# A change to a kernel

A Trainium2 kernel in raw Bass. Each change is traced through the code before it is run; then its result is given, and at the end why.

## The inputs

From the reference program:

~~~python
D_MODEL = 2048
BATCH = 1
SEQ = 256
DEPTH = 1
N_MIXERS = 2
N_META = 16
CONV_WIDTH = 31
HEAD_DIM = 64
N_HEADS = D_MODEL // HEAD_DIM
N_KV_HEADS = N_HEADS // 8
GROUP = N_HEADS // N_KV_HEADS
WINDOW = 128
BLOCK = 128
N_BUCKETS = 32
MAX_DISTANCE = 128
D_FF = ((8 * D_MODEL + 3 * 256 - 1) // (3 * 256)) * 256
QKV_WIDTH = (N_HEADS + 2 * N_KV_HEADS) * HEAD_DIM
RMS_EPS = 1e-6
LN_EPS = 1e-5
NEG_INF = -1e30
CHUNK = 64
CONV_WIDTH_2 = 1024
CONV_K = 3
SGU_WIDTH = 1024
SGU_HEADS = 8
SGU_HEAD_DIM = SGU_WIDTH // SGU_HEADS
SGU_BLOCK = 128
N_BRANCH = 2
IN_COLS = 3 * CONV_WIDTH_2 + 2 * SGU_WIDTH + N_BRANCH * D_MODEL
N_GROUPS = 4
EXPERTS_PER_GROUP = 4
N_EXPERTS = N_GROUPS * EXPERTS_PER_GROUP
TOP_K_INNER = 2
D_EXPERT = D_MODEL // 4
EPS = 1e-6
_drawn_inputs = setup_inputs
def setup_inputs(seed=0):
    out = dict(first_inputs(seed))
    for name, value in second_inputs(seed + 1).items():
        if name != "x":
            out[name + "_2"] = value
    return out
def setup_inputs(seed=0):
    import zlib
    import numpy as np
    out = dict(_drawn_inputs(seed))
    spreads = {}
    factors = {'norm_ffn_post': 3.191,
     'norm_mix_g_2': 3.529,
     'sgu_ln_g_2': 8.0,
     'sgu_ln_b_2': 29.941,
     'sgu_b_s_2': 6.987,
     'norm_ffn_g_2': 4.716,
     'b_router_group_2': 4.571,
     'b_router_expert_2': 64.0,
     'norm_final_g_2': 7.892}
    for name, (base, spread) in spreads.items():
        noise = np.random.default_rng([zlib.crc32(name.encode()), seed]).standard_normal(out[name].shape)
        drawn = base * np.exp(spread * noise) if base else spread * noise
        out[name] = jnp.asarray(drawn.astype(out[name].dtype))
    for name, factor in factors.items():
        out[name] = (out[name] * factor).astype(out[name].dtype)
    return out
~~~

## The kernel

This version passes the check below. Parts that the changes do not touch are left out, as marked.

~~~python
from contextlib import ExitStack, contextmanager
import concourse.bass as bass
from concourse import mybir
ALU = mybir.AluOpType
ACT = mybir.ActivationFunctionType
AX_X = mybir.AxisListType.X
F32 = mybir.dt.float32
F32R = mybir.dt.float32r
BF16 = mybir.dt.bfloat16
I32 = mybir.dt.int32
P = 128
PANEL = 2048
RING = 4
BANK = 512
ds = bass.ds
class Tally:
    def __init__(self, sem):
        self.sem, self.base, self.k = sem, 0, 0
    def mark(self, instruction):
        instruction.then_inc(self.sem, 1)
        self.k += 1
    def wait(self, eng, back=0):
        eng.wait_ge(self.sem, self.base + (self.k - back))
@contextmanager
def rounds(eng, count, *counted):
    before = [t.k for t, _ in counted]
# ... lines 27 to 41 left out
):
    D = x.shape[2]
    T = x.shape[1]
# ... lines 45 to 47 left out
    TOK = T // P
    NC = D // BANK
# ... lines 50 to 54 left out
    CW = conv_w_2.shape[2]
    CT = CW // P
    SW = sgu_ln_g_2.shape[1]
# ... lines 58 to 60 left out
    GROUPS = w_router_group_2.shape[2]
    EXPERTS = w_exp_gate_2.shape[1]
    PER = EXPERTS // GROUPS
    DE = w_exp_gate_2.shape[3]
    ET = DE // P
# ... lines 66 to 69 left out
    A = 0
    B = A + 2 * KT
# ... lines 72 to 79 left out
    G = UP + 2 * CT
    MOE = G + KT
    JOB = 3 * PER * ET
# ... lines 83 to 88 left out
    with ctx:
# ... lines 90 to 92 left out
        def sem(name):
            return ctx.enter_context(nc.semaphore(name))
# ... lines 95 to 99 left out
        raw = sb("raw", [P, RING, PANEL])
        whi = sb("whi", [P, 2, PANEL], F32R)
        wlo = sb("wlo", [P, 2, PANEL], F32R)
        xT = sb("xT", [P, KT * 2 * TM], F32R)
        h = sb("h", [P, TOK, D])
        tmp = sb("tmp", [P, TOK, D])
        gB = sb("gB", [P, D])
# ... lines 107 to 114 left out
        st = sb("st", [P, 96])
# ... lines 116 to 118 left out
        ps = ctx.enter_context(nc.psum_tensor("ps", [P, 8, BANK], F32))
# ... lines 120 to 130 left out
        UT = 2 * KT
# ... lines 132 to 148 left out
        hT, hT_last = (moe_r[:, hT_at + b * 2 * ET * P:hT_at + (b + 1) * 2 * ET * P].rearrange("p (o k c) -> p o k c", o=2, k=ET)
                       for b in range(2))
        iota = moe_f[:, 0:P]
        tok_rows = tmp[:, 0, :]
# ... lines 153 to 155 left out
        V_DW = P
# ... lines 157 to 159 left out
        SSQ, SS, RT, RS, MV, BN, SLOTW = 0, 8, 12, 16, 20, 24, 48
# ... lines 161 to 164 left out
        hi_ready = sem("hi_ready")
        lo_pool = sem("lo_pool")
        lo_ready = sem("lo_ready")
        mm_done = sem("mm_done")
# ... lines 169 to 174 left out
        gain_in = sem("gain_in")
# ... lines 176 to 181 left out
        ssq_ready = sem("ssq_ready")
# ... lines 183 to 185 left out
        xn_ready = sem("xn_ready")
# ... lines 187 to 244 left out
        rows_ready = sem("rows_ready")
        rows_turned = sem("rows_turned")
        xg_hi = sem("xg_hi")
        xg_lo = sem("xg_lo")
        sig_g = sem("sig_g")
        gsl_ready = sem("gsl_ready")
        hid_e = sem("hid_e")
# ... lines 252 to 263 stand in the diff
        w_exp_g = w_exp_gate_2.rearrange("l e d f -> (l e d) f")
        w_exp_u = w_exp_up_2.rearrange("l e d f -> (l e d) f")
        w_exp_d = w_exp_down_2.rearrange("l e f d -> (l e f) d")
        block = ctx.enter_context(nc.Block())
        @block.sync
        def _(sp):
            def panel(n, s, src, rows, first=False):
                slot = s % RING
                if not first:
                    if isinstance(n, int) and n + s - RING < B:
                        sp.wait_ge(lo_pool, n + s - RING + 1)
                    else:
                        sp.wait_ge(lo_ready, n + (s - RING - B + 1))
                dst = raw[:, slot, :].rearrange("p (k c) -> p k c", c=rows)
                sp.dma_start(dst, src).then_inc(raw_in[slot], 16)
            def columns(w, c, width=P):
                return w[:, ds(c, width)].rearrange("(k p) n -> p k n", p=P)
            def rows_of(w, r):
                return w[ds(r, P), :].rearrange("(a p) n -> p a n", p=P)
            for t in range(TOK):
                sp.dma_start(h[:, t, :], x[0, t * P:(t + 1) * P, :]).then_inc(x_in[t], 16)
            for src, at in ((norm_mix_pre, V_PRE), (conv_b_in, V_BIN), (conv_b_dw, V_BDW), (conv_ln_g, V_LG),
                            (conv_ln_b, V_LB), (norm_ffn_pre, V_FPRE), (norm_mix_g_2, V_MIX2)):
                r = src.rearrange("a (k p) -> (a k) p", p=P)
                sp.dma_start(vst[at:at + r.shape[0], 0, :], r).then_inc(vec_in, 16)
            taps = conv_w_dw[0].rearrange("t (k p) -> (t k) p", p=P)
            for q in range(4):
                r = min(P, TAPS * KT - q * P)
                sp.dma_start(vst[0:r, 1 + q, :], taps[q * P:q * P + r, :]).then_inc(vec_in, 16)
            sp.dma_start(vst[0:3 * CT, 5, :], conv_w_2[0].rearrange("t (k p) -> (t k) p", p=P)).then_inc(vec_in, 16)
# ... lines 294 to 297 left out
            with sp.Fori(1, B // 4) as r:
                n = r * 4
                for s in range(4):
                    m, g = divmod(s, 2)
                    slot = s
                    sp.wait_ge(lo_pool, n + (s - RING + 1))
                    dst = raw[:, slot, :].rearrange("p (k c) -> p k c", c=P)
                    sp.dma_start(dst, columns(w_in, n * (P // 2) + (g * D + m * P))).then_inc(raw_in[slot], 16)
# ... lines 306 to 320 left out
            with sp.Fori(0, (8) // 4) as r:
                j = r * 4
                for s in range(4):
                    src = w_in_2[0, ds((j + s) * (2 * P), 2 * P), 3 * CW + SW:3 * CW + 2 * SW]
                    panel(j + ZV, s, src.rearrange("(k p) n -> p k n", p=P), SW)
            with sp.Fori(0, (2 * CT) // 4) as r:
                j = r * 4
                for s in range(4):
                    m, g = divmod(s, 2)
                    panel(j + CH, s, columns(w_in_2[0], j * (P // 2) + (m * P + (1 + g) * CW)), P)
            for first, col, count in ((BG, 0, CT), (U, 3 * CW, CT), (GT, 3 * CW + 2 * SW, 2 * KT)):
                with sp.Fori(0, (count) // 4) as r:
                    j = r * 4
                    for s in range(4):
                        panel(j + first, s, columns(w_in_2[0], (j + s) * P + col), P)
            with sp.Fori(0, (2 * CT) // 4) as r:
                j = r * 4
                for s in range(4):
                    m, g = divmod(s, 2)
                    w = (w_up_conv_2, w_up_sgu_2)[g][0]
                    panel(j + UP, s, columns(w, j * P + m * 2 * P, 2 * P), 2 * P)
            with sp.Fori(0, (KT) // 4) as r:
                j = r * 4
                for s in range(4):
# ... lines 345 to 352 stand in the diff
            def job(n, e0):
                expert_in(w_exp_g, n, 0, e0)
                expert_in(w_exp_u, n, 4, e0)
                with sp.Fori(0, PER - 1) as e:
                    expert_in(w_exp_g, n + e * 12, 8, e0 + e + 1)
                    expert_in(w_exp_u, n + e * 12, 12, e0 + e + 1)
                    expert_down(n + e * 12, 16, e0 + e)
                expert_down(n, JOB - 4, e0 + (PER - 1))
            with sp.Fori(0, GROUPS) as g:
                job(g * JOB + MOE, g * PER)
            sp.wait_ge(jobs_ready, 1)
            extra = nc.sync.value_load(sti[0:1, 0:1], min_val=GROUPS, max_val=GROUPS + 1)
            over = nc.sync.value_load(sti[0:1, 1:2], min_val=0, max_val=GROUPS - 1)
# ... lines 366 to 374 stand in the diff
            own.mark(pool.memset(ident[:, :], 0.0))
            pool.memset(ones[:, :], 1.0).then_inc(ones_ready, 1)
            pool.memset(zrow[:, :], 0.0).then_inc(ones_ready, 1)
            own.wait(pool)
            pool.affine_select(out=ident[:, :], in_=ident[:, :], compare_op=ALU.not_equal, fill=1.0, base=0,
                               pattern=[[-1, P]], channel_multiplier=1).then_inc(ident_ready, 1)
            pool.wait_ge(ssq_ready, 3)
            pool.memset(uext[:, :, 0:PAD], 0.0).then_inc(pad_ready, 1)
            with pool.Fori(0, KT // 2) as r:
                n = r * 4
                for s in range(4):
                    pool.wait_ge(hi_ready, n + (s + 1))
                    pool.tensor_tensor(wlo[:, s % 2, :], raw[:, s, :], whi[:, s % 2, :], ALU.subtract).then_inc(lo_pool, 1)
# ... lines 388 to 392 left out
            pool.dma_start(gB[0:1, :], conv_b_out).then_inc(gain_in, 16)
            pool.wait_ge(open_done, 1)
            pool.dma_start(gB[:, :], norm_mix_post.to_broadcast([P, D])).then_inc(gain_in, 16)
            pool.wait_ge(post_done, 8)
            pool.dma_start(gB[:, :], norm_ffn_post.to_broadcast([P, D])).then_inc(gain_in, 16)
            pool.wait_ge(post_done, 16)
            pool.dma_start(gB[:, 0:SW], sgu_ln_g_2.to_broadcast([P, SW])).then_inc(gain_in, 16)
            pool.dma_start(gB[:, SW:2 * SW], sgu_ln_b_2.to_broadcast([P, SW])).then_inc(gain_in, 16)
            pool.wait_ge(gain_in, 80)
            for t in range(TOK):
                pool.wait_ge(v_norm, t + 1)
                own.mark(pool.tensor_tensor(vbuf[:, t, :], vbuf[:, t, :], gB[:, 0:SW], ALU.mult))
                own.wait(pool)
                pool.tensor_tensor(vbuf[:, t, :], vbuf[:, t, :], gB[:, SW:2 * SW], ALU.add).then_inc(v_ready, 1)
            pool.wait_ge(v_ready, 2)
            pool.dma_start(gB[:, :], norm_ffn_g_2.to_broadcast([P, D])).then_inc(gain_in, 16)
# ... lines 409 to 414 left out
            pool.dma_start(gB[:, :], norm_final_g_2.rearrange("(a d) -> a d", a=1).to_broadcast([P, D])).then_inc(gain_in, 16)
            pool.wait_ge(spat_done, 1)
            own.mark(pool.memset(wsT[:, 0, :], 1.0))
            own.wait(pool)
            pool.affine_select(out=wsT[:, 0, :], in_=wsT[:, 0, :], compare_op=ALU.is_gt, fill=0.0, base=0,
                               pattern=[[1, P]], channel_multiplier=-1).then_inc(tri_ready, 1)
# ... lines 421 to 426 stand in the diff
            fn = nc.scalar.activation
            def hi(n, s):
                if not (isinstance(n, int) and n + s < 2):
                    a.wait_ge(mm_done, n + (s - 1))
                a.wait_ge(raw_in[s % RING], n * 4 + (16 * (s // RING) + 16))
                fn(whi[:, s % 2, :], raw[:, s % RING, :], ACT.Copy).then_inc(hi_ready, 1)
            def root(src, dst, scale, eps):
                fn(dst, src, ACT.Sqrt, bias=eps, scale=scale).then_inc(root_ready, 1)
            def warm(q):
                fn(st[:, WARM + q:WARM + q + 1], st[:, EPS_AT:EPS_AT + 1], ACT.Sqrt)
            def squares(src, t, rows_in=P):
                fn(tiles[0:rows_in, 8 * t:8 * t + 8, :].rearrange("p k c -> p (k c)"), src, ACT.Square,
                   accum_out=st[0:rows_in, SS + t:SS + t + 1]).then_inc(ssq_ready, 1)
            a.dma_start(gB[0:META, :], meta_tokens).then_inc(meta_in, 16)
            a.wait_ge(var_ready, 3)
            warm(2)
# ... lines 443 to 445 left out
            squares(gB[0:META, :], 2, META)
            a.wait_ge(x_in[1], 16)
            squares(h[:, 1, :], 1)
            a.wait_ge(ssq_ready, 3)
            root(st[:, SS:SS + 3], st[:, RT:RT + 3], 1.0 / D, st[:, EPS_AT:EPS_AT + 1])
            a.wait_ge(scale_ready, 1)
            fn(tmp[:, 0, :], h[:, 0, :], ACT.Copy, scale=st[:, RS:RS + 1]).then_inc(xn_ready, 1)
# ... lines 453 to 458 left out
            for k in range(KT):
                a.wait_ge(turned, k + 1)
                fn(xTA[:, k, 0:TM], ps[:, k % 4, 0:TM], ACT.Copy,
                   scale=vcol[:, V_PRE + k:V_PRE + k + 1]).then_inc(xhi_ready, 1)
            hi(0, 1)
            def a_group(g):
                for s in range(4):
# ... lines 466 to 469 left out
                    if s % 2:
                        fn(sgA[:, m, :], ps[:, 4 + s, 0:TM], ACT.Sigmoid,
                           bias=vcol[:, ds(g * 2 + (V_BIN + KT + m), 1)]).then_inc(sig_a, 1)
            def diagonals(g, count):
                a.wait_ge(pe_taps, g * 2 + 2)
                for m in range(2):
                    for q in range(count):
                        tap = TAPS - count + q
                        fn(diag[:, m * KT + q, :], ident[:, :], ACT.Copy,
                           scale=vcol[:, ds(g * 2 + (V_DW + tap * KT + m), 1)]).then_inc(diag_ready, 1)
# ... lines 480 to 485 left out
            for q in range(4):
                a.wait_ge(cent, q + 1)
                fn(tmp[:, q // 2, (q % 2) * 4 * T:(q % 2 + 1) * 4 * T],
                   cv[:, 4 * q:4 * q + 4, :].rearrange("p k c -> p (k c)"), ACT.Square).then_inc(sq_done, 1)
            a.wait_ge(ws_turned, 1)
            for b in range(2):
                fn(wsT[:, 4 * b:4 * b + 4, :].rearrange("p h i -> p (h i)"), ps[:, 2 + b, :], ACT.Copy).then_inc(ws_ready, 1)
            a.wait_ge(sums_done, 2)
            root(ps[:, 0, T:2 * T], rstdb, 1.0 / D, st[:, LN_EPS_AT:LN_EPS_AT + 1])
            def silu_tile(j, s):
                a.wait_ge(z_ready, j + (s + 1))
                a.wait_ge(u_ready, j + (s - 1 + 2))
                fn(sg[:, s % 2, :], xs[:, s % 2, :], ACT.Sigmoid).then_inc(zs_ready, 1)
            def split_act(src, step, s, panel, ready=None):
                if ready is not None:
                    a.wait_ge(ready[0], ready[1])
                if panel is not None:
                    a.wait_ge(mm_done, panel - 1)
                fn(act[:, s % 2, 0, :], src, ACT.Copy).then_inc(act_hi, 1)
# ... lines 505 to 526 left out
            def post(q, n):
                warm(q)
                for t in range(TOK):
                    if t == 0:
                        a.wait_ge(tok_done, q + 1)
                    else:
                        a.wait_ge(mm_done, n)
                    for c in range(NC):
                        b = t * NC + c
                        if b >= 3:
                            a.wait_ge(ssq_ready, 3 + 10 * q + b - 2)
                        fn(wk[:, (b % 3) * BANK:(b % 3 + 1) * BANK], ps[:, b, :], ACT.Square,
                           accum_out=st[:, SSQ + b:SSQ + b + 1]).then_inc(ssq_ready, 1)
# ... lines 540 to 552 left out
            def turn(count, gain, bank):
                for k in range(KT):
                    a.wait_ge(turned, KT * count + k + 1 + (k + 1) % 2)
                    b = bank + k // 2 % 4
                    fn(xT5[:, k, 0:T], ps[:, b, k % 2 * T:k % 2 * T + T], ACT.Copy,
                       scale=vcol[:, gain + k:gain + k + 1]).then_inc(xhi_ready, 1)
            post(0, C)
            turn(1, V_FPRE, 0)
            def half(f, s, bank):
                a.wait_ge(feat_free, f + (s + 4 - 1))
                fn(t1[:, s % 2, :], ps[:, bank, T:2 * T], ACT.Copy).then_inc(feat_half, 1)
            with a.Fori(0, FT // 2) as g:
                for s in range(4):
                    a.wait_ge(mm_done, g * 4 + (C + s + 1))
                    half(g * 4 + F_C, s, 4 + s)
                    hi(g * 4 + C, s + 2)
                    if s % 2:
                        a.wait_ge(feat_free, g * 4 + (F_C + s + 4))
                        a.wait_ge(hid_ready, g * 2 + (s // 2 + 2 - 1))
                        fn(sg[:, s // 2, :], xs[:, s // 2, :], ACT.Sigmoid).then_inc(sig_c, 1)
# ... lines 573 to 590 left out
            for b in range(4):
                fn(vscr[:, b * BANK:(b + 1) * BANK], ps[:, b, :], ACT.Square).then_inc(vsq, 1)
            for b in range(4):
                a.wait_ge(varg, b + 1)
                fn(vscr[:, b * BANK:(b + 1) * BANK], vscr[:, b * BANK:(b + 1) * BANK], ACT.Sigmoid).then_inc(vsig, 1)
            hi(CH, 2)
            for t in range(TOK):
                a.wait_ge(var_ready, 7 + t + 1)
                fn(st[:, RT + t:RT + t + 1], st[:, MV + 2 * t + 1:MV + 2 * t + 2], ACT.Sqrt, bias=st[:, EPS_AT:EPS_AT + 1]).then_inc(root_ready, 1)
            def halves(n0, f0, j, first=False):
                for s in range(4):
                    a.wait_ge(mm_done, j + (n0 + s + 1))
# ... lines 603 to 610 left out
            with a.Fori(0, (CT) // 4) as r:
                j = r * 4
                for s in range(4):
                    f = F_E + U - CH
                    a.wait_ge(mm_done, j + (U + s + 1))
# ... lines 616 to 618 left out
                    fn(sg[:, s % 2, :], xs[:, s % 2, :], ACT.Square).then_inc(usq, 1)
                    a.wait_ge(uarg, j + (s + 1))
                    fn(sg[:, s % 2, :], sg[:, s % 2, :], ACT.Sigmoid).then_inc(usig, 1)
            a.sem_inc(gate_ready, 2)
            def gt_group(j, last=False):
                for s in range(4):
                    f = F_E + GT - CH
                    a.wait_ge(mm_done, j + (GT + s + 1))
# ... lines 627 to 630 left out
                    fn(tile_of(tiles, j, s), xs[:, s % 2, :], ACT.Sigmoid).then_inc(gate_ready, 1)
# ... lines 632 to 634 left out
            a.wait_ge(mm_done, UP)
            for q in range(4):
                src = yc if q < 2 else tiles[:, UT:UT + CT, :]
# ... lines 638 to 640 left out
                fn(xT5[:, 4 * q:4 * q + 4, 0:T], src[:, k:k + 4, :], ACT.Copy).then_inc(pair_hi, 1)
                if q == 1:
                    hi(UP, 1)
            with a.Fori(0, (2 * CT) // 4) as r:
                j = r * 4
                for s in range(4):
                    a.wait_ge(mm_done, j + (UP + s + 1))
# ... lines 648 to 650 left out
            for s in range(2):
                a.wait_ge(fused_done, 1)
                fn(act[:, s, 0, :], tiles[:, s, :], ACT.Copy).then_inc(act_hi, 1)
# ... lines 654 to 662 left out
            warm(4)
            pre(23, 24)
            for t in range(TOK):
                a.wait_ge(xn_ready, 7 + t + 1)
                fn(tH[:, t, :], tmp[:, t, :], ACT.Copy).then_inc(thi_ready, 1)
            for q in range(8):
                a.wait_ge(tt_turned, q + 1)
                fn(tiles[:, 2 * q:2 * q + 2, :].rearrange("p k c -> p (k c)"), ps[:, q, :], ACT.Copy).then_inc(tt_ready, 1)
            a.wait_ge(r_shift, 1)
# ... lines 672 to 686 stand in the diff
            gathered(0, 0)
            for q in range(4):
                if q < 3:
                    gathered(0, q + 1)
                gathered_hi(0, q)
            a.wait_ge(r_shift, 2)
            fn(st[:, 80:88], st[:, 72:80], ACT.Exp).then_inc(r_exp, 1)
            a.wait_ge(jobs_ready, 1)
            jobs = nc.scalar.value_load(sti[0:1, 0:1], min_val=GROUPS, max_val=GROUPS + 1)
            with a.Fori(0, jobs) as jb:
                n = jb * JOB + MOE
                hi(n, 0)
                hi(n, 1)
                result_hi()
# ... lines 701 to 706 left out
                fn(SelT, ps[:, 3, 0:2 * P].rearrange("p (t c) -> p t c", t=TOK), ACT.Copy).then_inc(selT_ready, 1)
                fn(st[:, SLOTW:SLOTW + PER], ps[:, 3, 2 * P:2 * P + PER], ACT.Copy).then_inc(selT_ready, 1)
                def gate_up(n, s0, turn_at):
# ... lines 710 to 714 left out
                    hi(n, s0 + 7)
# ... lines 716 to 719 left out
                gate_up(n, JOB - 16, jb * PER + PER - 1)
                hi(n, JOB - 8)
                gathered(jb * 4 + 4, 0)
                hi(n, JOB - 7)
                gathered(jb * 4 + 4, 1)
                hi(n, JOB - 6)
                gathered_hi(jb * 4 + 4, 0)
                gathered(jb * 4 + 4, 2)
                hi(n, JOB - 5)
                turned_hi(jb * PER + PER, hT_last)
                gathered_hi(jb * 4 + 4, 1)
                hi(n, JOB - 4)
                gathered(jb * 4 + 4, 3)
                gathered_hi(jb * 4 + 4, 2)
                hi(n, JOB - 3)
# ... lines 735 to 747 stand in the diff
            V = nc.vector
            def lo(n, s):
                v.wait_ge(hi_ready, n + (s + 1))
                V.tensor_tensor(wlo[:, s % 2, :], raw[:, s % RING, :], whi[:, s % 2, :], ALU.subtract).then_inc(lo_ready, 1)
            def flat(x3):
                return x3.rearrange("p k c -> p (k c)")
            def tile_of(t, j, s):
                if isinstance(j, int):
                    return t[:, j + s, :]
                return t[:, ds(j + s, 1), :].rearrange("p a c -> p (a c)")
            V.memset(st[:, 0:EPS_AT], 0.0).then_inc(var_ready, 1)
            V.memset(st[:, EPS_AT:EPS_AT + 1], RMS_EPS).then_inc(var_ready, 1)
            V.memset(st[:, LN_EPS_AT:LN_EPS_AT + 1], LN_EPS).then_inc(var_ready, 1)
# ... lines 761 to 765 left out
            V.reciprocal(st[:, RS:RS + 3], st[:, RT:RT + 3]).then_inc(scale_ready, 1)
            v.wait_ge(scale_ready, 1)
            V.tensor_scalar(tmp[:, 1, :], h[:, 1, :], st[:, RS + 1:RS + 2], None, ALU.mult).then_inc(xn_ready, 1)
            V.tensor_scalar(gB[0:META, :], gB[0:META, :], st[0:META, RS + 2:RS + 3], None, ALU.mult).then_inc(xn_ready, 1)
# ... lines 770 to 774 left out
            v.sem_inc(glu_done, 2)
            v.wait_ge(pad_ready, 1)
            def glu(g, m):
                v.wait_ge(sig_a, g * 2 + (m + 1))
                V.scalar_tensor_tensor(out=uext[:, ds(g * 2 + m, 1), PAD:EXT].rearrange("p a c -> p (a c)"),
                                       in0=ps[:, 4 + 2 * m, 0:TM], scalar=vcol[:, ds(g * 2 + (V_BIN + m), 1)],
                                       in1=sgA[:, m, :], op0=ALU.add, op1=ALU.mult).then_inc(glu_done, 1)
            def conv_pair(g, taken, last=False):
                dsts = [cv[:, ds(g * 2 + m, 1), :].rearrange("p a c -> p (a c)") for m in range(2)]
                accs = [ps[:, 1, m * T:(m + 1) * T] for m in range(2)]
                for tap in range(TAPS - taken):
                    if tap == TAPS // 2 and not last:
                        glu(g + 1, 0)
                    for m in range(2):
                        src = uext[:, ds(g * 2 + m, 1), tap:tap + T].rearrange("p a c -> p (a c)")
# ... lines 790 to 793 left out
                        else:
                            own.wait(v, 1)
# ... lines 796 to 798 left out
                own.wait(v)
                for m in range(2):
                    v.wait_ge(pe_taps, g * 2 + (m + 1 + 2))
                    V.tensor_tensor(dsts[m], dsts[m], ps[:, 2 + m, 0:T], ALU.add).then_inc(conv_done, 1)
# ... lines 803 to 811 left out
            own.wait(v)
# ... lines 813 to 819 left out
            own.wait(v)
            v.sem_inc(u_ready, 2)
            def norm_tile(j, s):
# ... lines 823 to 826 left out
                own.wait(v)
                gcol = vcol[:, ds(j + (V_LG + s), 1)]
                bcol = vcol[:, ds(j + (V_LB + s), 1)]
                V.tensor_scalar(t, t, gcol, bcol, ALU.mult, ALU.add).then_inc(z_ready, 1)
# ... lines 831 to 834 left out
            def split_act(src, s, count):
                v.wait_ge(act_hi, count)
                V.tensor_tensor(act[:, s % 2, 1, :], src, act[:, s % 2, 0, :], ALU.subtract).then_inc(act_lo, 1)
# ... lines 838 to 857 left out
            def post(q, gain, n):
                v.wait_ge(gain_in, gain)
# ... lines 860 to 1025 left out
            for q in range(4):
                src = yc if q < 2 else tiles[:, UT:UT + CT, :]
# ... lines 1028 to 1063 left out
            for t in range(TOK):
# ... lines 1065 to 1068 left out
                for c in range(NC):
                    hc = h[:, t, c * BANK:(c + 1) * BANK]
# ... lines 1071 to 1076 left out
            at = [0]
# ... lines 1078 to 1179 left out
            def result_lo(count, chunks=range(NC)):
                for c in chunks:
                    v.wait_ge(y_hi, count + (c + 1))
                    V.tensor_tensor(yh[:, 1, c * BANK:(c + 1) * BANK], ps[:, 4 + c, :], yh[:, 0, c * BANK:(c + 1) * BANK],
                                    ALU.subtract).then_inc(y_lo, 1)
            def take(t, count, chunks=range(NC), bank=4):
                for c in chunks:
                    v.wait_ge(scat_done, count + (NC * t + c + 1))
                    hc = h[:, t, c * BANK:(c + 1) * BANK]
                    V.tensor_tensor(hc, hc, ps[:, bank + c, :], ALU.add).then_inc(add_done, 1)
# ... lines 1190 to 1192 left out
            def hidden(n, last, weight, count):
                v.wait_ge(mm_done, n + last)
# ... lines 1195 to 1205 left out
            jobs = nc.vector.value_load(sti[0:1, 0:1], min_val=GROUPS, max_val=GROUPS + 1)
            with v.Fori(0, jobs) as jb:
# ... lines 1208 to 1244 left out
                gate_up(n, JOB - 16, jb * PER + PER, jb * PER + PER - 1)
                lo(n, JOB - 8)
                hidden(n, JOB - 8, SLOTW + PER - 1, jb * PER + PER)
                lo(n, JOB - 7)
                lo(n, JOB - 6)
                gathered_lo(jb * 4 + 4, 0)
                lo(n, JOB - 5)
                turned_lo(jb * PER + PER, hT_last)
                gathered_lo(jb * 4 + 4, 1)
                lo(n, JOB - 4)
                gathered_lo(jb * 4 + 4, 2)
                lo(n, JOB - 3)
# ... lines 1257 to 1272 stand in the diff
            tr = nc.tensor.transpose
            pe.wait_ge(ident_ready, 1)
            pe.wait_ge(ones_ready, 2)
            pe.wait_ge(vec_in, 16 * 12)
            for r in range(6):
# ... lines 1278 to 1280 left out
            def a_hi_products(k, slot, bank):
                w = whi[:, slot, k * P:(k + 1) * P]
                mm(ps[:, bank, 0:TM], w, xTA[:, k, 0:TM], start=(k == 0), stop=False)
                mm(ps[:, bank, 0:TM], w, xTA[:, k, TM:2 * TM], start=False, stop=False)
            pe.sem_inc(pe_taps, 2)
            pe.wait_ge(xn_ready, 3)
            pe.wait_ge(vec_ready, 1)
            pe.wait_ge(hi_ready, 1)
# ... lines 1289 to 1304 left out
            def a_group(g, first=False, sums=True):
                for s in range(4):
                    bank = 4 + s
                    if not first:
                        pe.wait_ge(glu_done, g * 2 + (s // 2 - 2 + 1 + 2))
                    if not (first and s == 0):
                        pe.wait_ge(hi_ready, g * 4 + (s + 1))
# ... lines 1312 to 1317 left out
                    i.then_inc(mm_done, 1)
# ... lines 1319 to 1322 left out
            def conv_taps(g, back, count):
# ... lines 1324 to 1326 left out
                for m in range(2):
                    for q in range(count):
                        tap = TAPS - count + q
                        pe.wait_ge(diag_ready, g * (2 * PE_TAPS) + (2 * back * PE_TAPS + m * count + q + 1))
                        src = uext[:, ds(g * 2 + (2 * back + m), 1), tap:tap + T].rearrange("p a c -> p (a c)")
                        i = mm(ps[:, 2 + m, 0:T], diag[:, m * KT + q, :], src, start=(q == 0), stop=(q == count - 1))
                    i.then_inc(pe_taps, 1)
            def conv_sums(g, at):
                pe.wait_ge(conv_done, g * 2 + (at + 2))
                for m in range(2):
                    src = cv[:, ds(g * 2 + (at + m), 1), :].rearrange("p a c -> p (a c)")
# ... lines 1338 to 1351 left out
            for q in range(4):
                pe.wait_ge(sq_done, q + 1)
                for k in range(4):
                    at = (q % 2) * 4 * T + k * T
                    i = mm(ps[:, 0, T:2 * T], ones[:, :], tmp[:, q // 2, at:at + T], start=False, stop=True, skip_group_check=True)
            i.then_inc(sums_done, 1)
            pe.wait_ge(gain_in, 16)
# ... lines 1359 to 1364 left out
            def row_panel(n, s, step):
                pe.wait_ge(hi_ready, n + (s + 1))
# ... lines 1367 to 1376 left out
                pe.wait_ge(lo_ready, n + (s + 1 - B))
                all_banks(0, wlo).then_inc(mm_done, 1)
            def last_row_panel(n, s, step):
                pe.wait_ge(hi_ready, n + (s + 1))
                pe.wait_ge(act_hi, step)
                pe.wait_ge(act_lo, step)
                for t in range(TOK):
                    for part, w in ((0, whi), (1, whi), (0, wlo)):
                        if w is wlo:
                            pe.wait_ge(lo_ready, n + (s + 1 - B))
# ... lines 1387 to 1401 left out
            def turn(count, bank):
                pe.wait_ge(xn_ready, 3 + 2 * count)
                for q in range(KT // 2):
                    if q >= 4:
                        pe.wait_ge(xlo_ready, KT * count + 2 * (q - 3))
                    for k in range(2):
                        for t in range(TOK):
                            at = (2 * q + k) * P
                            i = tr(ps[:, bank + q % 4, k * T + t * P:k * T + (t + 1) * P], tmp[:, t, at:at + P], ident[:, :])
                    i.then_inc(turned, 2)
            def feature_panel(n, s, f, bank, k0=0, count=KT, part=0, width=P, arrival=None):
# ... lines 1413 to 1415 left out
                for k in range(count):
                    at = k * width + part * P
# ... lines 1418 to 1422 left out
                for k in range(count):
                    at = k * width + part * P
# ... lines 1425 to 1444 left out
            for q in range(8):
# ... lines 1446 to 1453 left out
                pe.wait_ge(hi_ready, ZV + q + 1)
# ... lines 1455 to 1457 left out
                pe.wait_ge(lo_ready, ZV + q + 1 - B)
                banks(0, wlo).then_inc(mm_done, 1)
# ... lines 1460 to 1464 left out
            for hd in range(HEADS):
                for t in range(TOK):
                    at = (hd % 2) * T + t * P
# ... lines 1468 to 1471 left out
            def up_group(j, arrival=None):
                for s in range(4):
# ... lines 1474 to 1477 left out
                    i.then_inc(mm_done, 1)
# ... lines 1479 to 1510 left out
            mm(ps[:, 1, 8:12], ones[:, :], ohg[:, 4:8], start=False, stop=True).then_inc(rank_done, 1)
            pe.wait_ge(tlo_ready, 2)
            gates = wk[:, GATE:GATE + 8]
            def gather(count, q):
                if not (isinstance(count, int) and count + q == 0):
                    pe.wait_ge(rows_ready, count + q)
# ... lines 1517 to 1521 left out
            def turn_rows(count, q):
                pe.wait_ge(rows_ready, count + (q + 1))
# ... lines 1524 to 1528 left out
            def in_panel(n, s, q, bank):
                pe.wait_ge(hi_ready, n + (s + 1))
                for o in range(2):
                    for k in range(4):
                        mm(ps[:, bank, :], xg[:, o, 4 * q + k, :], whi[:, s % 2, k * DE:(k + 1) * DE],
                           start=(q == 0 and o == 0 and k == 0), stop=False)
                pe.wait_ge(lo_ready, n + (s + 1 - B))
                for k in range(4):
                    i = mm(ps[:, bank, :], xg[:, 0, 4 * q + k, :], wlo[:, s % 2, k * DE:(k + 1) * DE],
                           start=False, stop=(q == 3 and k == 3))
                i.then_inc(mm_done, 1)
            def expert_in(n, s0, bank):
                for q in range(4):
                    in_panel(n, s0 + q, q, bank)
            def down_panel(n, s, r, src):
                def banks(o, w):
                    for c in range(NC):
                        i = mm(ps[:, 4 + c, :], src[:, o, r, :], w[:, s % 2, c * BANK:(c + 1) * BANK],
                               start=False, stop=True, skip_group_check=True)
                    return i
                pe.wait_ge(hi_ready, n + (s + 1))
                banks(0, whi)
# ... lines 1551 to 1566 stand in the diff
            def scatter_second(jb, c):
                pe.wait_ge(add_done, jb * 8 + (24 + c + 1))
                scatter(1, 4, (c,))
            for b in range(4, 8):
                open_bank(b)
            pe.wait_ge(tri_ready, 3)
            pe.wait_ge(sel_ready, 2)
            gather(0, 0)
            for q in range(4):
# ... lines 1576 to 1581 stand in the diff
                n = jb * JOB + MOE
                pe.wait_ge(xg_hi, jb * 4 + 4)
                pe.wait_ge(xg_lo, jb * 4 + 4)
                in_panel(n, 0, 0, 0)
                in_panel(n, 1, 1, 0)
# ... lines 1587 to 1612 left out
                pe.wait_ge(add_done, jb * 8 + (24 + 2 * NC))
# ... lines 1614 to 1623 left out
                in_panel(n, JOB - 12, 0, 1)
                in_panel(n, JOB - 11, 1, 1)
                in_panel(n, JOB - 10, 2, 1)
# ... lines 1627 to 1630 left out
                in_panel(n, JOB - 9, 3, 1)
                gather(jb * 4 + 4, 1)
                pe.wait_ge(hT_lo, jb * PER + PER - 1)
                down_panel(n, JOB - 8, 0, hT)
                turn_rows(jb * 4 + 4, 0)
                gather(jb * 4 + 4, 2)
                down_panel(n, JOB - 7, 1, hT)
                turn_hidden(jb * PER + PER)
                turn_rows(jb * 4 + 4, 1)
                down_panel(n, JOB - 6, 2, hT)
                gather(jb * 4 + 4, 3)
                turn_rows(jb * 4 + 4, 2)
                down_panel(n, JOB - 5, 3, hT)
# ... lines 1644 to 1655 stand in the diff
        'sgu_w_s_2', 'sgu_b_s_2', 'w_up_conv_2', 'w_up_sgu_2', 'w_out_2', 'norm_ffn_g_2', 'w_router_group_2',
        'b_router_group_2', 'w_router_expert_2', 'b_router_expert_2', 'w_exp_gate_2', 'w_exp_up_2',
        'w_exp_down_2', 'norm_final_g_2']
def kernel(**inputs):
    import numpy as np
# ... lines 1661 to 1672 left out
~~~

## The check

Each version is built for the chip and then run in the instruction-level simulator with its race detector on. The run must end, and the outputs must be finite and agree with the reference within bounds. A version can fail by a data race, a semaphore race, a deadlock, NaN or inf, wrong values, a read of memory that it has not written, or a refusal by the build. The simulator fills memory that was never written with NaN and refuses most reads of bytes that still belong to an earlier tile.

## Change 1, to the kernel above

~~~diff
--- before.py
+++ after.py
@@ -252,12 +252,20 @@
         hid_turned = sem("hid_turned")
         hT_hi = sem("hT_hi")
         hT_lo = sem("hT_lo")
+        y_full = sem("y_full")
         y_hi = sem("y_hi")
         y_lo = sem("y_lo")
         scat_done = sem("scat_done")
         add_done = sem("add_done")
-        fin_ready = sem("fin_ready")
         out_done = sem("out_done")
+        fin_scat = sem("fin_scat")
+        fin_added = sem("fin_added")
+        fin_gained = sem("fin_gained")
+        fin_sq = sem("fin_sq")
+        fin_sum = sem("fin_sum")
+        fin_scale = sem("fin_scale")
+        fin_t0 = sem("fin_t0")
+        fin_t1 = sem("fin_t1")
         act_own = sem("act_own")
         dve_own = sem("dve_own")
         pool_own = sem("pool_own")
@@ -345,8 +353,8 @@
                     panel(j + G, s, rows_of(w_out_2[0], (j + s) * P), D)
             def expert_in(w, n, s0, e):
                 for q in range(4):
-                    src = w[ds(e * D + q * (ET * P), ET * P), :].rearrange("(k p) f -> p k f", p=P)
-                    panel(n, s0 + q, src, DE)
+                    src = w[ds(e * D + q * (ET * P), ET * P), :].rearrange("(a p k) f -> p a (k f)", a=1, p=P)
+                    panel(n, s0 + q, src, ET * DE)
             def expert_down(n, s0, e):
                 for r in range(ET):
                     panel(n, s0 + r, w_exp_d[ds(e * DE + r * P, P), :].rearrange("(a p) n -> p a n", p=P), D)
@@ -366,9 +374,12 @@
             with sp.If(extra > GROUPS):
                 job(MOE + GROUPS * JOB, over * PER)
             sp.end_ifs()
-            sp.wait_ge(fin_ready, 2)
-            sp.dma_start(out[0].rearrange("(t p) d -> p t d", p=P), tmp[:, :, :]).then_inc(out_done, 16)
-            sp.wait_ge(out_done, 16)
+            for half in range(2):
+                at = half * (D // 2)
+                for t, done in enumerate((fin_t0, fin_t1)):
+                    sp.wait_ge(done, 2 * half + 2)
+                    sp.dma_start(out[0, t * P:(t + 1) * P, at:at + D // 2], tmp[:, t, at:at + D // 2]).then_inc(out_done, 16)
+            sp.wait_ge(out_done, 64)
         @block.gpsimd
         def _(pool):
             own = Tally(pool_own)
@@ -421,6 +432,11 @@
             pool.wait_ge(mm_done, MOE)
             pool.iota(iota.bitcast(I32), pattern=[[1, P]], base=1, channel_multiplier=0).then_inc(tri_ready, 1)
             pool.memset(SelT.bitcast(F32), 0.0).then_inc(tri_ready, 1)
+            pool.wait_ge(gain_in, 112)
+            for c in range(NC):
+                pool.wait_ge(fin_added, 2 * c + 2)
+                pool.tensor_tensor(tmp[:, 1, c * BANK:(c + 1) * BANK], h[:, 1, c * BANK:(c + 1) * BANK],
+                                   gB[:, c * BANK:(c + 1) * BANK], ALU.mult).then_inc(fin_gained, 1)
         @block.scalar
         def _(a):
             own = Tally(act_own)
@@ -672,15 +688,20 @@
             fn(st[:, 64:72], st[:, 56:64], ACT.Exp).then_inc(r_exp, 1)
             def gathered(count, q):
                 a.wait_ge(gath_done, count + (q + 1))
-                fn(tok_rows[:, q * BANK:(q + 1) * BANK], ps[:, 0, :], ACT.Copy).then_inc(rows_ready, 1)
+                fn(tok_rows[:, q * BANK:(q + 1) * BANK].rearrange("s (k p) -> s k p", p=P),
+                   ps[:, 0, :].rearrange("s (p k) -> s k p", p=P), ACT.Copy).then_inc(rows_ready, 1)
             def gathered_hi(count, q):
                 a.wait_ge(rows_turned, count + (q + 1))
                 fn(xg[:, 0, 4 * q:4 * q + 4, :].rearrange("p k c -> p (k c)"), ps[:, 3 - 2 * (q % 2), :], ACT.Copy).then_inc(xg_hi, 1)
             def turned_hi(count, dst):
                 a.wait_ge(hid_turned, count)
                 fn(dst[:, 0, :, :].rearrange("p k c -> p (k c)"), ps[:, 2, :], ACT.Copy).then_inc(hT_hi, 1)
-            def result_hi():
+            def result_hi(count=None):
                 for c in range(NC):
+                    if count is not None and c < NC - 1:
+                        a.wait_ge(y_full, count + c + 1)
+                    elif count is not None:
+                        a.wait_ge(mm_done, jobs * JOB + MOE)
                     fn(yh[:, 0, c * BANK:(c + 1) * BANK], ps[:, 4 + c, :], ACT.Copy).then_inc(y_hi, 1)
             def silu_gate():
                 fn(gsl, ps[:, 0, :], ACT.Sigmoid).then_inc(sig_g, 1)
@@ -735,13 +756,21 @@
                 hi(n, JOB - 2)
                 gathered_hi(jb * 4 + 4, 3)
                 hi(n, JOB - 1)
-            a.wait_ge(mm_done, jobs * JOB + MOE)
-            result_hi()
+            warm(5)
+            result_hi(jobs * (NC - 1))
+            for c in range(NC):
+                for t in range(TOK):
+                    a.wait_ge(fin_added, 2 * c + t + 1)
+                    fn(raw[:, c, t * BANK:(t + 1) * BANK], h[:, t, c * BANK:(c + 1) * BANK], ACT.Square,
+                       accum_out=st[:, SSQ + NC * t + c:SSQ + NC * t + c + 1]).then_inc(fin_sq, 1)
+            a.wait_ge(fin_sum, 2)
             for t in range(TOK):
-                a.wait_ge(add_done, jobs * 8 + (24 + NC * (t + 1)))
-                fn(tmp[:, t, :], h[:, t, :], ACT.Square, accum_out=st[:, SS + t:SS + t + 1]).then_inc(ssq_ready, 1)
-                a.wait_ge(ssq_ready, 25 + t + 1)
                 root(st[:, SS + t:SS + t + 1], st[:, RT + t:RT + t + 1], 1.0 / D, st[:, EPS_AT:EPS_AT + 1])
+            a.wait_ge(fin_scale, 2)
+            for c in range(NC):
+                a.wait_ge(fin_gained, c + 1)
+                tc = tmp[:, 1, c * BANK:(c + 1) * BANK]
+                fn(tc, tc, ACT.Copy, scale=st[:, RS + 1:RS + 2]).then_inc(fin_t1, 1)
         @block.vector
         def _(v):
             own = Tally(dve_own)
@@ -1257,16 +1286,26 @@
                 lo(n, JOB - 2)
                 gathered_lo(jb * 4 + 4, 3)
                 lo(n, JOB - 1)
-            result_lo(jobs * 4)
-            take(0, jobs * 8)
-            take(1, jobs * 8, bank=0)
+            result_lo(jobs * 4, (0, 1))
+            for c in range(NC):
+                for t in range(TOK):
+                    v.wait_ge(fin_scat, 2 * c + t + 1)
+                    hc = h[:, t, c * BANK:(c + 1) * BANK]
+                    V.tensor_tensor(hc, hc, ps[:, 4 * (1 - t) + c, :], ALU.add).then_inc(fin_added, 1)
+                if c + 2 < NC:
+                    result_lo(jobs * 4, (c + 2,))
+            v.wait_ge(fin_sq, TOK * NC)
+            for t in range(TOK):
+                V.reduce_sum(st[:, SS + t:SS + t + 1], st[:, SSQ + NC * t:SSQ + NC * (t + 1)], AX_X).then_inc(fin_sum, 1)
             for t in range(TOK):
                 v.wait_ge(root_ready, 14 + t + 1)
-                own.mark(V.reciprocal(st[:, RS + t:RS + t + 1], st[:, RT + t:RT + t + 1]))
-                own.wait(v)
-                v.wait_ge(gain_in, 112)
-                V.scalar_tensor_tensor(out=tmp[:, t, :], in0=h[:, t, :], scalar=st[:, RS + t:RS + t + 1],
-                                       in1=gB[:, :], op0=ALU.mult, op1=ALU.mult).then_inc(fin_ready, 1)
+                V.reciprocal(st[:, RS + t:RS + t + 1], st[:, RT + t:RT + t + 1]).then_inc(fin_scale, 1)
+            v.wait_ge(fin_scale, 1)
+            v.wait_ge(gain_in, 112)
+            for c in range(NC):
+                V.scalar_tensor_tensor(out=tmp[:, 0, c * BANK:(c + 1) * BANK], in0=h[:, 0, c * BANK:(c + 1) * BANK],
+                                       scalar=st[:, RS:RS + 1], in1=gB[:, c * BANK:(c + 1) * BANK],
+                                       op0=ALU.mult, op1=ALU.mult).then_inc(fin_t0, 1)
         @block.tensor
         def _(pe):
             mm = nc.tensor.matmul
@@ -1551,16 +1590,24 @@
                 banks(1, whi)
                 pe.wait_ge(lo_ready, n + (s + 1 - B))
                 banks(0, wlo).then_inc(mm_done, 1)
+            def last_down_panel(n, s, r, src):
+                pe.wait_ge(hi_ready, n + (s + 1))
+                pe.wait_ge(lo_ready, n + (s + 1 - B))
+                for c in range(NC):
+                    for o, w in ((0, whi), (1, whi), (0, wlo)):
+                        i = mm(ps[:, 4 + c, :], src[:, o, r, :], w[:, s % 2, c * BANK:(c + 1) * BANK],
+                               start=False, stop=True, skip_group_check=True)
+                    i.then_inc(y_full if c < NC - 1 else mm_done, 1)
             def turn_hidden(count):
                 pe.wait_ge(hid_e, count)
                 for k in range(ET):
                     i = tr(ps[:, 2, k * P:(k + 1) * P], hid[:, k * P:(k + 1) * P], ident[:, :])
                 i.then_inc(hid_turned, 1)
-            def scatter(t, bank, chunks=range(NC)):
+            def scatter(t, bank, chunks=range(NC), done=None):
                 for c in chunks:
                     mm(ps[:, bank + c, :], SelT[:, t, :], yh[:, 0, c * BANK:(c + 1) * BANK], start=True, stop=False)
                     mm(ps[:, bank + c, :], SelT[:, t, :], yh[:, 1, c * BANK:(c + 1) * BANK],
-                       start=False, stop=True).then_inc(scat_done, 1)
+                       start=False, stop=True).then_inc(done or scat_done, 1)
             def scatter_first(jb, c):
                 pe.wait_ge(y_lo, jb * 4 + (c + 1))
                 scatter(0, 4, (c,))
@@ -1576,6 +1623,7 @@
                 if q < 3:
                     gather(0, q + 1)
                 turn_rows(0, q)
+            pe.sem_inc(y_full, NC - 1)
             pe.wait_ge(jobs_ready, 1)
             jobs = nc.tensor.value_load(sti[0:1, 0:1], min_val=GROUPS, max_val=GROUPS + 1)
             with pe.Fori(0, jobs) as jb:
@@ -1644,12 +1692,14 @@
                 pe.wait_ge(hT_lo, jb * PER + PER)
                 down_panel(n, JOB - 4, 0, hT_last)
                 turn_rows(jb * 4 + 4, 3)
-                for r in range(1, ET):
+                for r in range(1, ET - 1):
                     down_panel(n, JOB - 4 + r, r, hT_last)
-            pe.wait_ge(y_lo, jobs * 4 + 4)
-            scatter(0, 4)
+                last_down_panel(n, JOB - 1, ET - 1, hT_last)
             pe.wait_ge(xg_lo, jobs * 4 + 4)
-            scatter(1, 0)
+            for c in range(NC):
+                pe.wait_ge(y_lo, jobs * 4 + c + 1)
+                scatter(0, 4, (c,), fin_scat)
+                scatter(1, 0, (c,), fin_scat)
 _INS = ['x', 'meta_tokens', 'conv_w_in', 'conv_b_in', 'conv_w_dw', 'conv_b_dw', 'conv_ln_g', 'conv_ln_b',
         'conv_w_out', 'conv_b_out', 'norm_mix_pre', 'norm_mix_post', 'norm_ffn_pre', 'norm_ffn_post',
         'ffn_w_gate', 'ffn_w_up', 'ffn_w_down', 'norm_mix_g_2', 'w_in_2', 'conv_w_2', 'sgu_ln_g_2', 'sgu_ln_b_2',
~~~

### Trace

**Step 1. Inventory, in diff order.**
- Semaphores: `fin_ready` goes. `y_full`, `fin_scat`, `fin_added`, `fin_gained`, `fin_sq`, `fin_sum`, `fin_scale`, `fin_t0` and `fin_t1` come.
- SP `expert_in`: source view "(a p k) f -> p a (k f)", row width ET*DE, into `raw`.
- SP tail: four stores of half rows of `tmp`, with `out_done` waited to 64.
- Pool tail: `tmp[:,1,c]` = h * gB, counted on `fin_gained`.
- ACT `gathered`: permuted copy from bank 0 to `tok_rows`. `result_hi` takes an optional count.
- ACT tail: `warm(5)`, squares into `raw` with sums in SSQ columns, two roots, in-place scaling of `tmp[:,1]`.
- DVE tail: interleaved `result_lo` and adds, two `reduce_sum`, two reciprocals, four chunks of `tmp[:,0]`.
- PE: `last_down_panel` on banks 4..7, `scatter(done=)`, `sem_inc(y_full, 3)`, tail scatters per chunk on banks 4+c and c.

**Step 2. Do the weights and activations still agree in feature order?** D=2048, DE=512, ET=4. Each source slice has 512 rows. With a=1, p=128, k=4, partition p receives rows 4p..4p+3, so `raw[p, k*512+f]` is row q*512+4p+k. k and f have strides 512 and 1, so they merge. In `panel`, rows=2048 makes the destination [128,1,2048], equal to the source.

PE uses `whi[:, s % 2, k * DE:(k + 1) * DE]` against `xg[:, o, 4 * q + k, :]`, so that block must have feature 4p+k on partition p. `gathered` reads `ps[:, 0, :].rearrange("s (p k) -> s k p", p=P)` and writes column k*128+p, so block k holds features 4p+k. The transpose puts that on partition p. Both halves of `xg` come from the transposed rows. The body of `gathered_lo` is left out, but its partner reads the same PSUM. The permutations match for all q. A strided fp32 ACT read of PSUM is legal, only slow.

**Step 3. Counts of `y_full`.** PE adds 3 before the loop and 3 per job. After jobs-1 jobs the value is 3*jobs. ACT waits for `jobs * (NC - 1)` + c + 1. With jobs=4 this is 13, 14, 15, while the value before the last job's panel is 12. Each threshold needs every earlier increment, including the `sem_inc`, so no other set of increments meets it. c=3 waits on `mm_done` at jobs*JOB+MOE, which only the last panel's final matmul reaches.

**Step 4. `last_down_panel`.** r=1,2 use `down_panel` on JOB-3 and JOB-2, and r=3 uses s=JOB-1. Nothing is skipped. Products per bank are hi·hi, lo·hi and hi·lo as before, with start=False, and banks are independent. `mm_done` rises once.

Could the early `lo_ready` wait close a cycle? `lo(n, 47)` needs `hi(n, 47)`, which waits for `mm_done` n+46, panels 0..45. It also follows `gathered_lo(…,3)`, whose `xg_hi` needs `turn_rows(…,3)`, already issued by PE before panel 45. Panel 46 needs only `lo(n, 46)`. There is no cycle.

Inside the loop, the next job's `result_hi()` follows `hi(n,1)`, which waits for `mm_done` n+0. The previous job's four banks are complete by then.

**Step 5. PSUM in the tail.** ACT reads bank 4 after `y_full`, while PE may write 5..7: different banks. DVE's `result_lo` for c waits for `y_hi` jobs*4+c+1, after ACT's read of that bank. PE's `scatter(0, 4, (c,))` waits for `y_lo` jobs*4+c+1, so both readers of bank 4+c have finished.

Banks 0..3: PE first waits for `xg_lo` jobs*4+4, after the last reads of banks 1 and 3. Bank 0 was released by `rows_ready`, bank 2 by `hT_lo`. DVE's add for (c,t) waits for 2c+t+1 and reads `ps[:, 4 * (1 - t) + c, :]`: bank 4 at 1, bank 0 at 2, bank 5 at 3, and for c=3 banks 7 and 3 at 7 and 8. This is PE's order.

**Step 6. Progress of the interleaving.** DVE does lo 0, lo 1, adds 0, lo 2, adds 1, lo 3, adds 2, adds 3. PE chunk 2 needs lo 2, which needs only adds 0, which need PE chunk 0. Chunk 3 likewise needs adds 1. It drains. `yh` overwrite is also safe: `y_full` of the last panel comes after all previous scatters on PE.

**Step 7. Does the scratch use of `raw` hit a live panel?** ACT writes `raw[:, c, t*512…]`, slots 0..3, at most 1024 columns. All DMAs into them were awaited by `hi` through `raw_in`. DVE's reads in `lo` are followed by `lo_ready`, which PE awaited before `fin_scat`, which leads to `fin_added`. ACT waits for `fin_added`, so the chain holds. SP queues no further panel, since its optional job matches `jobs`.

**Step 8. The statistics.** Squares fill SSQ 0..7, index 4t+c, giving `fin_sq`=8. DVE waits for 8, reduces columns 0..3 and 4..7 into SS, and `fin_sum` reaches 2. ACT's roots raise `root_ready` to 15 and 16, as waited. The reciprocals write RS. DVE waits for `fin_scale` 1 before using RS+0 as a scalar. ACT waits for 2 before RS+1. The removed `ssq_ready` waits went together with their increments.

`warm(5)` writes `st[:, WARM+5]`. WARM's value is left out, so whether that column is free or within 96 cannot be shown. Its source EPS_AT is initialised.

**Step 9. `tmp` and `gB`.** `gain_in` reaches 112 with the seventh Pool DMA (16 each), and both Pool and DVE wait for 112. Pool waits for `fin_added` 2c+2, so h[:,1,c] is final: 2, 4, 6, 8. It touches SBUF only. It writes `tmp[:,1]` while later scatters still read `yh` and `SelT`. Their declarations are left out. `yh` needs 2*2048 words and row 0 is `tok_rows`, so it cannot fit inside row 1. `SelT` has an F32R type like `moe_r`, but its place is not printed.

`tmp[:,0]` was last read by `turn_rows(…,3)`, which ended before `fin_scat`. ACT scales chunk c after `fin_gained` c+1. The Trainium skill's GPSIMD page says a Pool instruction's completion covers all eight cores, so this cross-engine read is safe.

**Step 10. Stores.** Half 0 waits for 2 on `fin_t0` and `fin_t1`: chunks 0 and 1, columns 0..1023. Half 1 waits for 4. Later chunk writes miss the columns being stored. Four DMAs give 64, and only the full total is awaited, so sharing the semaphore does not matter.

**Step 11. Weighing.** No printed line gives a fault. The riskiest new access is Pool's early write of `tmp[:,1]`, ordered after h by `pool.wait_ge(fin_added, 2 * c + 2)`. The remaining doubt is hidden placement: WARM+5 and `SelT`. Next is the new squares output in `raw`, closed by the `lo_ready` wait in `last_down_panel`. The forecast is a pass.

Verdict before the run: it passes the check (chance of passing: 84 in 100).

### Result

The version passed the check. It also gave the right result on a Trainium2 chip.

## Why change 1 passed

A near version failed with a data race:

~~~text
RaceCondition: Single-core race (core 0)
READ(gB) without proper synchronization with prior op WRITE(gB) that updates gain_in to 112, but this READ only waited on gain_in >= 96. The prior op is SDMA packets on SWDGE queue 0 (qPoolDynamic) engines 0,1,2,3,4,5,6,7,8,9,10,11,12,13,14,15 (#9 on engine 0).
Prior Instruction I-1127 :  PL DMACopy wait:S[xn_ready]>=9 out=[dt.float32@gB_set:[[2048, 128], [1, 2048]]] in=[dt.float32@in_norm_final_g_2_set:[[0, 128], [1, 2048]]] queue=qPoolDynamic mode=Copy oob_is_err=True cce_op=AluOpType.bypass single_packet=False ant_dge_precooked=False  update:S[gain_in]+=16
[cut]
~~~

From that version to this one:

~~~diff
--- before.py
+++ after.py
@@ -758,5 +758,5 @@
                 hi(n, JOB - 1)
             warm(5)
-            result_hi(jobs * (NC - 1) - (NC - 1))
+            result_hi(jobs * (NC - 1))
             for c in range(NC):
                 for t in range(TOK):
@@ -1302,4 +1302,5 @@
                 V.reciprocal(st[:, RS + t:RS + t + 1], st[:, RT + t:RT + t + 1]).then_inc(fin_scale, 1)
             v.wait_ge(fin_scale, 1)
+            v.wait_ge(gain_in, 112)
             for c in range(NC):
                 V.scalar_tensor_tensor(out=tmp[:, 0, c * BANK:(c + 1) * BANK], in0=h[:, 0, c * BANK:(c + 1) * BANK],
@@ -1623,4 +1624,5 @@
                     gather(0, q + 1)
                 turn_rows(0, q)
+            pe.sem_inc(y_full, NC - 1)
             pe.wait_ge(jobs_ready, 1)
             jobs = nc.tensor.value_load(sti[0:1, 0:1], min_val=GROUPS, max_val=GROUPS + 1)
~~~

The easiest break was DVE's read of the final gain row. Pool's seventh `gB` DMA (`norm_final_g_2`) raises `gain_in` from 96 to 112, and only the full count shows that its bytes have landed, as the DMA skill page says. The change removes the old DVE block, including its `v.wait_ge(gain_in, 112)`. The new chunks of `tmp[:, 0, ...]` read `gB` on DVE, and the new `v.wait_ge(gain_in, 112)` before them is what orders that read. The `fin_scale` wait covers only the scalar. The Pool wait does not cover DVE, since DVE never waits on `fin_gained`.

The near version lacked exactly that DVE line. Its message names the write I-1127, the DMA that takes `gain_in` to 112, and a READ of `gB` that had waited only for 96. The reader is not named; it is likely the first DVE `scalar_tensor_tensor`, since Pool's own 112 wait is not among the differing lines.

The other two differences cancel out. The near base `jobs * (NC - 1) - (NC - 1)` without the `sem_inc` and the present base `jobs * (NC - 1)` with it ask for the same increments, so neither explains the message.

The trace in hindsight. The forecast was right. Step 9 decided it: "both Pool and DVE wait for 112", with `gain_in` recounted as seven DMAs of 16. It gave this one clause and ranked Pool's write of `tmp[:,1]` as riskiest; the near run shows that the DVE gain wait is a place where the code really breaks.



Step 2 rested on the left-out body of `gathered_lo`, step 5 on left-out lines for `hT_lo`, step 8 on the unprinted value of WARM, and step 9 on the unprinted places of `yh` and `SelT`. The simulator pass and the right result on the chip settle these doubts for this version's tested run.

To carry over. When a tail is split over engines and the block holding a DMA wait is removed, check that each engine reading the loaded buffer still has its own ordered path to the full count of the last DMA; another engine's wait does not serve unless it is linked by a semaphore.
